# A change to a kernel

A Trainium2 kernel in raw Bass. Each change is traced through the code before it is run; then its result is given, and at the end why.

## The inputs

From the reference program:

~~~python
D_MODEL = 1024
BATCH = 1
SEQ = 256
DEPTH = 2
HEAD_DIM = 64
MIX_WIDTH = D_MODEL
MOBA_HEADS = 6
MLSTM_HEADS = 4
SWA_Q_HEADS = 6
SWA_KV_HEADS = 2
MOBA_WIDTH = MOBA_HEADS * HEAD_DIM
MLSTM_WIDTH = MLSTM_HEADS * HEAD_DIM
SWA_Q_WIDTH = SWA_Q_HEADS * HEAD_DIM
SWA_KV_WIDTH = SWA_KV_HEADS * HEAD_DIM
MOBA_BLOCK = 256
MOBA_TOPK = 3
MOBA_Q_CHUNK = 64
MLSTM_CHUNK = 64
CONV_WIDTH = 4
SWA_WINDOW = 128
ROPE_THETA = 10000.0
D_FF = 4 * D_MODEL
NORM_EPS = 1e-6
IN_SPLITS = (MOBA_WIDTH, MOBA_WIDTH, MOBA_WIDTH, SWA_Q_WIDTH, SWA_KV_WIDTH, SWA_KV_WIDTH, 2 * MLSTM_WIDTH, MLSTM_WIDTH, MLSTM_WIDTH, MLSTM_HEADS, MLSTM_HEADS)
IN_WIDTH = sum(IN_SPLITS)
GRID_W = 64
CTX_LEN = 256
N_Q_HEADS = 8
N_KV_HEADS = 2
GQA_GROUP = N_Q_HEADS // N_KV_HEADS
ATTN_WIDTH = N_Q_HEADS * HEAD_DIM
KV_WIDTH = N_KV_HEADS * HEAD_DIM
CONV_GROUPS = 4
CONV_WIDTH_2 = CONV_GROUPS * 64
CONV_K = 3
FOURIER_GROUPS = 4
FOURIER_GROUP_DIM = 64
N_BRANCHES = 3
D_FF_2 = 4 * D_MODEL
Q_BLOCK = 128
def setup_inputs(seed=0):
    out = dict(first_inputs(seed))
    for name, value in second_inputs(seed + 1).items():
        if name != "x":
            out[name + "_2"] = value
    return out
def setup_inputs(seed=0):
    import zlib
    import numpy as np
    out = dict(_drawn_inputs(seed))
    spreads = {}
    factors = {'conv_b': 4.109,
     'igate_b': 41.654,
     'mlstm_norm': 4.577,
     'moba_q_norm': 8.0,
     'moba_k_norm': 8.0,
     'swa_q_norm': 8.0,
     'swa_k_norm': 8.0,
     'swa_sinks': 3.645,
     'ctx_2': 8.0,
     'c_ctx_2': 3.045,
     'b_mod_2': 4.688,
     'g_norm1_2': 4.441,
     'g_norm2_2': 3.526,
     'g_q_2': 8.0,
     'g_k_2': 8.0}
    for name, (base, spread) in spreads.items():
        noise = np.random.default_rng([zlib.crc32(name.encode()), seed]).standard_normal(out[name].shape)
        drawn = base * np.exp(spread * noise) if base else spread * noise
        out[name] = __import__('jax').numpy.asarray(drawn.astype(out[name].dtype))
    for name, factor in factors.items():
        out[name] = (out[name] * factor).astype(out[name].dtype)
    return out
~~~

## The kernel

This version passes the check below. Parts that the changes do not touch are left out, as marked.

~~~python
from contextlib import ExitStack
import numpy as np
import concourse.bass as bass
from concourse import mybir
F32 = mybir.dt.float32
F32R = mybir.dt.float32r
ALU = mybir.AluOpType
ACT = mybir.ActivationFunctionType
AX_X = mybir.AxisListType.X
P = 128
D = 1024
KT = D // P
S = 256
NT = S // P
DEPTH = 2
# ... lines 16 to 34 left out
RAW_N, HL_N = 3, 4
# ... lines 36 to 45 left out
M_SH, M_SC, M_GT = (0, 24), (8, 32), (16, 40)
# ... lines 47 to 56 left out
        self.m_in = Slot(c, l > 0)
        self.c_in = self.m_in.next
        self.m_o = Slot(self.c_in + 12, True)
        self.c_o = self.m_o.next
        self.m_mlp = Slot(self.c_o + 4, True)
        self.c_mlp = self.m_mlp.next
# ... lines 63 to 68 left out
        self.p, self.layer, self.stream = p, (0, 0, 1)[p], (1, 0, 0)[p]
# ... lines 70 to 72 left out
        self.m_in = Slot(self.c, True)
        self.c_in = self.m_in.next
        self.m_o = Slot(self.c_in + 23, not mini)
        self.c_o = self.m_o.next
        self.m_mlp = Slot(self.c_o + 4, not mini)
        self.c_mlp = self.m_mlp.next
# ... lines 79 to 82 left out
        self.src = 3 * DEPTH + 4 * p + mini
        self.norm = 2 * DEPTH + 2 * p + mini
        self.pow = 5 * DEPTH + 3 * p + 2 * mini
        self.mlp = DEPTH + p
# ... lines 87 to 103 left out
def shape_constants():
# ... lines 105 to 109 left out
    low = np.float32(-1e30)
# ... lines 111 to 138 left out
def build(nc, a, out):
    with ExitStack() as ctx:
# ... lines 141 to 149 left out
        RAW = sb("RAW", [P, RAW_N, CW])
        HI = sb("HI", [P, HL_N, CW], F32R)
        LO = sb("LO", [P, HL_N, CW], F32R)
        X = sb("X", [P, NT, D])
        at_ah = at[0]
        AH = sb("AH", [P, KT, S], F32R)
        AL = sb("AL", [P, KT, S], F32R)
        at_yn = at[0]
        YN = sb("YN", [P, NT, D])
# ... lines 159 to 168 left out
        PAR = sb("PAR", [P, 256])
        MOD = sb("MOD", [P, DEPTH, 48, 2])
# ... lines 171 to 196 left out
        SCL = sb("SCL", [P, DEPTH, 2, KT, 2])
# ... lines 198 to 212 left out
        TMP = sb("TMP", [P, 2, 512], F32, at_pm)
# ... lines 214 to 226 left out
        TM = sb("TM", [P, 2, 512], F32, at_pt)
# ... lines 228 to 230 left out
        CTX = sb("CTX", [P, NT, D])
# ... lines 232 to 245 left out
        PS = ctx.enter_context(nc.psum_tensor("PS", [P, 8, 512], F32))
# ... lines 247 to 270 left out
        s_tp = sem("transposed")
        s_thi = sem("activation_high")
        s_tlo = sem("activation_low")
# ... lines 274 to 358 left out
        def chunks1(l):
# ... lines 360 to 366 left out
            yield tiled(w, l, 0, KT, 1536, 256), KT, 256
            yield from halves(w, l, C_LV)
            yield from mod_chunks(LAYERS[l].m_o)
            for c in (0, 512):
                yield from halves(a["w_out"], l, c)
            yield from mod_chunks(LAYERS[l].m_mlp)
            yield from mlp_chunks(a["w_up"], a["w_down"], l)
        def chunk_words(c):
            return KT * 8 if c in NARROW else CW
        def chunks2(q):
            w, l = a["w_in_2"], q.layer
            if q.mini:
                yield tiled(w, l, 0, KT, B_K, 256), KT, 256
            yield from mod_chunks(q.m_in)
            for c in (0, 256, 512, B_F):
                yield tiled(w, l, 0, KT, c, 256), KT, 256
            yield from halves(w, l, B_Q)
            yield tiled(w, l, 0, KT, B_K, 256), KT, 256
# ... lines 385 to 390 left out
            yield from mod_chunks(q.m_o)
            for j in range(2):
                yield from halves(a["w_o_2"], l, 512 * j)
            yield from mod_chunks(q.m_mlp)
# ... lines 395 to 400 stand in the diff
        @block.sync
        def _(sp):
            sp.dma_start(X[:, :, :], a["x"][0].rearrange("(t p) d -> p t d", p=P)).then_inc(s_xin, 16)
            def load(c, src, kt, n):
                sp.wait_ge(s_lo, c + 1)
                dst = RAW[:, c % RAW_N, 0:kt * n].rearrange("p (a n) -> p a n", a=kt)
                sp.dma_start(dst, src).then_inc(s_raw[c % RAW_N], 16)
            for l in range(DEPTH):
                for k, (src, kt, n) in enumerate(chunks1(l)):
                    c = LAYERS[l].m_in.c + k
                    load(c, src, kt, n)
                    if c == LAYERS[-1].c_mlp:
                        sp.wait_ge(s_src, 3 * l + 2)
                        sp.dma_start(CTX[:, :, :], a["ctx_2"][0].rearrange("(t p) d -> p t d", p=P)).then_inc(s_ctx, 16)
            for q in PASSES:
                for k, (src, kt, n) in enumerate(chunks2(q)):
                    c = q.c - q.mini + k
                    load(c, src, kt, n)
# ... lines 419 to 440 left out
        def _(act):
            def cast(dst, src):
                return nc.scalar.copy(dst, src)
            chain = [0]
            def link(ins):
                chain[0] += 1
                ins.then_inc(s_av, 1)
                act.wait_ge(s_av, chain[0])
            n_cst, n_row = [0], [0]
            def const(dst, src):
                act.dma_start(dst, src).then_inc(s_cst, 16)
                n_cst[0] += 1
            def rows(dst, src):
                act.dma_start(dst, src.partition_broadcast(P)).then_inc(s_row, 16)
# ... lines 455 to 474 left out
            def parameters():
                act.wait_ge(s_par, 1)
                cast(PAR[:, 0:120], PS[:, 6, 0:120])
                cast(PAR[:, 128:236], PS[:, 7, 0:108]).then_inc(s_parc, 1)
                act.wait_ge(s_parc, 1)
            def silu_c():
                nc.scalar.activation(SGC[:, :], PAR[:, 64:80], ACT.Sigmoid).then_inc(s_cs, 1)
                act.wait_ge(s_cs, 2)
                cast(C4[:, :, 0:2], CS[:, :, :].rearrange("p s k -> p k s")).then_inc(s_c4, 1)
            def split(c):
# ... lines 485 to 487 left out
                cast(HI[:, c % HL_N, 0:n], RAW[:, c % RAW_N, 0:n]).then_inc(s_hi, 1)
# ... lines 489 to 491 left out
            def sum_squares(src):
                for t in range(NT):
                    last = nc.scalar.activation(YN[:, t, :], src[:, t, :], ACT.Square, accum_out=SSQ[:, t:t + 1])
                last.then_inc(s_ss, 1)
            def high(n, scale=None, shift=None, steps=range(4)):
                for s in steps:
                    act.wait_ge(s_tp, n + s - steps[0] + 1)
                    dst = AH[:, 2 * s:2 * s + 2, :].rearrange("p a n -> p (a n)")
# ... lines 500 to 512 stand in the diff
                    last = cast(dst[:, t, :], PS[:, 2 * pair + t, 0:n])
                last.then_inc(s_gfree, 1)
            def spare(m, j):
                if m.here:
                    ahead(m.c + j)
            def rows_out(m, banks):
                if m.here:
                    for j in range(2):
                        act.wait_ge(s_used, m.c + 2 * j + 2 + HL_N)
                        cast(ROWS[0:4, j, :], PS[0:4, banks[j], :]).then_inc(s_mrow, 1)
                    ahead(m.c + 2)
                    ahead(m.c + 3)
            def mlp(q, c, u):
                for i in range(4):
                    for j in range(8):
                        ahead(c + 8 * i + j)
                        if j < 4:
                            act.wait_ge(s_used, c + 8 * i + j + 1 + HL_N)
                            nc.scalar.activation(RL[:, j % 2, :], PS[:, 4 + (u + j) % 2, :], ACT.Relu).then_inc(s_rl, 1)
                            act.wait_ge(s_rl, 16 * q + 4 * i + j + 1)
                            nc.scalar.activation(HIDH[:, j // 2, 2 * (j % 2):2 * (j % 2) + 2, :].rearrange("p a n -> p (a n)"),
                                                 RL[:, j % 2, :], ACT.Square).then_inc(s_hh, 1)
            for l in range(DEPTH):
                L = LAYERS[l]
                c0, g0, u0, t0, h0 = L.c_in, GR1 * l, UC1 * l, 3 * l, 12 * l
                spare(L.m_in, 0)
# ... lines 539 to 553 left out
                for k in range(12):
# ... lines 555 to 557 left out
                    if k in (1, 2):
                        act.wait_ge(s_used, c0 + k + 1 + HL_N)
# ... lines 560 to 569 left out
                    if k == 6:
# ... lines 571 to 576 left out
                        nc.scalar.activation(GT2[:, :, :], GT2[:, :, :], ACT.Exp, scale=-1.0).then_inc(s_exm, 1)
# ... lines 578 to 597 left out
                def weights_turned(j):
                    act.wait_ge(s_mt, 3 * l + j + 1)
                    cast(PTM[:, j, :, :].rearrange("p a n -> p (a n)"), PS[:, 6 + MT_BANK[j], :]).then_inc(s_mtc, 1)
# ... lines 601 to 613 left out
                for h in range(14):
# ... lines 615 to 623 left out
                    if h == 4:
                        act.wait_ge(s_qk, 2 * l + 2)
                        cast(QK[:, :, NQK, :], QK[:, :, NQK - 1, :])
                        cast(QK[:, :, NQK + 1, :], QK[:, :, NQK - 2, :]).then_inc(s_qsw, 1)
# ... lines 628 to 637 left out
                spare(L.m_o, 0)
                spare(L.m_o, 1)
                high(4 * t0 + 4)
                rows_out(L.m_o, (4, 5))
                for k in range(4):
                    ahead(L.c_o + k)
                spare(L.m_mlp, 0)
                act.wait_ge(s_gfree, g0 + 8 + 2)
                sum_squares(X)
                spare(L.m_mlp, 1)
                high(4 * t0 + 8, lambda k: PAR[:, 16 + 8 * l + k:17 + 8 * l + k])
# ... lines 649 to 657 stand in the diff
                     PS[:, 6, :].rearrange("p (a n) -> p a n", a=2)).then_inc(s_qc2, 1)
            def gate_rows(n, banks):
                act.wait_ge(s_gt, n + 1)
                cast(GTB[:, 0:512], PS[:, banks[0], :])
                cast(GTB[:, 512:1024], PS[:, banks[1], :]).then_inc(s_gtc, 1)
            for q in PASSES:
                c0, g0, R = q.c_in, q.g, CTX if q.stream else X
                act.wait_ge(s_scl, q.layer + 1)
                if q.mini:
                    act.wait_ge(s_gfree, q.g - 1 + 2)
                    sum_squares(CTX)
                    high(q.t - 4, *norm_scale(q, 0, 1))
# ... lines 670 to 672 left out
                    cast(VB[:, 2:4, :], ZN[:, :, N_V:1024])
# ... lines 674 to 676 left out
                    cast(QK2[:, :, 10, :], QK2[:, :, 9, :])
                    cast(QK2[:, :, 11, :], QK2[:, :, 8, :]).then_inc(s_qw2, 1)
                    keys_out(q.qk - 1, 3 * (q.qk - 1), 1)
                    spare(q.m_in, 0)
                else:
                    spare(q.m_in, 0)
                    act.wait_ge(s_gfree, q.g + 2)
                sum_squares(R)
                spare(q.m_in, 1)
# ... lines 686 to 688 left out
                for k in range(19):
                    ahead(c0 + k)
                    if k < 3:
                        act.wait_ge(s_used, c0 + k + 1 + HL_N)
                        cast(UB[:, k, :, :].rearrange("p a n -> p (a n)"), PS[:, 4 + (q.u + k) % 2, :]).then_inc(s_ufree, 1)
# ... lines 694 to 707 left out
                    if k == 7:
                        act.wait_ge(s_fy, q.p + 1)
                        cast(YF[:, :, :].rearrange("p a n -> p (a n)"), PS[:, 6, :]).then_inc(s_fyc, 1)
                    if k >= 8 and k % 2 == 0:
                        j = k // 2 - 4
                        act.wait_ge(s_used, c0 + k + 1 + HL_N)
# ... lines 714 to 716 left out
                    if k == 9:
                        act.wait_ge(s_qk2, q.qk + 1)
                        cast(QK2[:, :, 10, :], QK2[:, :, 9, :])
                        cast(QK2[:, :, 11, :], QK2[:, :, 8, :]).then_inc(s_qw2, 1)
# ... lines 721 to 725 left out
                    for v in units(k):
# ... lines 727 to 733 left out
                        if v >= 4:
                            h, t = divmod(v - 4, 2)
                            act.wait_ge(s_o2, q.att + v - 4 + 1 + 2)
                            cast(YA[:, t, DH * h:DH * h + DH], PS[:, 2 + v % 2, 0:DH]).then_inc(s_oe2, 1)
                act.wait_ge(s_yc, q.p + 1)
                act.wait_ge(s_fyc, q.p + 1)
                act.wait_ge(s_used, c0 + 19 + HL_N)
                cast(AH[:, 0:2, :], YC[:, :, :])
                cast(AH[:, 2:4, :], YF[:, :, :]).then_inc(s_yh, 1)
# ... lines 743 to 761 left out
            for half in range(2):
                act.wait_ge(s_gfree, LP.g + GR2 - 1 + half + 2)
                cols = slice(512 * half, 512 * half + 512)
# ... lines 765 to 767 left out
        def _(dve):
            chain = [0]
            def link(ins):
                chain[0] += 1
                ins.then_inc(s_dv, 1)
                dve.wait_ge(s_dv, chain[0])
            tt, ts, stt = nc.vector.tensor_tensor, nc.vector.tensor_scalar, nc.vector.scalar_tensor_tensor
            for s, n in ((s_lo, RAW_N), (s_used, HL_N), (s_gfree, 2), (s_ufree, 2), (s_tlo, 2), (s_qtc, 2), (s_sm, 2), (s_pt, 2), (s_pe, 2), (s_o, 2), (s_oe, 2),
                         (s_qc2, 2), (s_e2, 2), (s_t2, 2), (s_p2, 2), (s_o2, 2), (s_oe2, 2)):
                dve.sem_inc(s, n)
            def split(c):
                dve.wait_ge(s_hi, c + 1)
                n = chunk_words(c)
                tt(LO[:, c % HL_N, 0:n], RAW[:, c % RAW_N, 0:n], HI[:, c % HL_N, 0:n].bitcast(F32),
                   ALU.subtract).then_inc(s_lo, 1)
# ... lines 783 to 785 left out
            def norm(n, m, src):
                dve.wait_ge(s_ss, n + 1)
                ts(MS[:, 0:2], SSQ[:, :], 1.0 / D, EPS, ALU.mult, ALU.add).then_inc(s_ms, 1)
                dve.wait_ge(s_rs, m + 1)
# ... lines 790 to 802 stand in the diff
                src = [PS[:, 2 * half + t, :] for t in range(NT)]
                if gate is not None:
                    dve.wait_ge(s_gfree, g + 2)
                    for t in range(NT):
                        last = tt(TM[:, t, :], src[t], gate[:, cols], ALU.mult)
                    link(last)
                    src = [TM[:, t, :] for t in range(NT)]
                for t in range(NT):
                    last = tt(res[:, t, cols], src[t], res[:, t, cols], ALU.add)
# ... lines 812 to 816 left out
            def mod_out(m, banks):
                if m.here:
                    for j in range(2):
# ... lines 820 to 822 left out
                        tt(MOD[:, l, k:k + 4, :], PS[:, banks[j], 0:8].rearrange("p (c s) -> p c s", s=2),
                           PAR[:, 128 + 48 * l + k:132 + 48 * l + k].unsqueeze(2).to_broadcast((P, 4, 2)),
                           ALU.add).then_inc(s_modc, 1)
            def mlp(q, c, u, m):
                for i in range(4):
                    for j in range(8):
                        ahead(c + 8 * i + j)
                        if j < 4:
                            cols = 2 * (j % 2)
                            hid = HIDH[:, j // 2, cols:cols + 2, :].rearrange("p a n -> p (a n)")
                            dve.wait_ge(s_rl, 16 * q + 4 * i + j + 1)
                            stt(U2[:, j % 2, :], PS[:, 4 + (u + j) % 2, :], 0.0, RL[:, j % 2, :], ALU.max,
                                ALU.mult).then_inc(s_ufree, 1)
                            dve.wait_ge(s_ufree, u + 4 * i + j + 1 + 2)
                            dve.wait_ge(s_hh, 16 * q + 4 * i + j + 1)
                            tt(HIDL[:, j // 2, cols:cols + 2, :].rearrange("p a n -> p (a n)"),
                               U2[:, j % 2, :], hid.bitcast(F32), ALU.subtract).then_inc(s_hl, 1)
                        if i == 0 and j == 0:
# ... lines 841 to 847 stand in the diff
            link(ts(NSK[:, :, :], SK[:, :, :], -1.0, None, ALU.mult))
            dve.wait_ge(s_cs, 1)
            tt(CS[:, :, :].rearrange("p s k -> p (s k)"), PAR[:, 64:80], SGC[:, :], ALU.mult).then_inc(s_cs, 1)
            dve.wait_ge(s_c4, 1)
            tt(C4[:, :, 2:4], CS[:, :, :].rearrange("p s k -> p k s"), C4[:, :, 0:2].bitcast(F32),
               ALU.subtract).then_inc(s_c4, 1)
            for l in range(DEPTH):
                L = LAYERS[l]
                c0, g0, u0, t0, h0 = L.c_in, GR1 * l, UC1 * l, 3 * l, 12 * l
                if l:
# ... lines 858 to 864 stand in the diff
                def parts(r):
                    h1, h2, z, gains = runs[r]
                    return QK[:, :, h1:h2, :], z.rearrange("p t (h d) -> p t h d", d=DH), h2 - h1, gains
                def qk_squares(r):
                    q, z, n, _ = parts(r)
                    dve.wait_ge(s_sq, 2 * l + r + 1)
                    link(nc.vector.tensor_reduce(MS[:, 0:2 * n].rearrange("p (t h) -> p t h", t=NT), q, AX_X, ALU.add))
                    ts(MS[:, 0:2 * n], MS[:, 0:2 * n], 1.0 / DH, EPS, ALU.mult, ALU.add).then_inc(s_ms, 1)
                def qk_norm(r):
# ... lines 874 to 876 left out
                    link(tt(q, z, rs.to_broadcast((P, NT, n, DH)), ALU.mult))
# ... lines 878 to 881 left out
                    link(last)
                def qk_sin(r):
# ... lines 884 to 887 left out
                    link(tt(z[:, :, :, 32:64], q[:, :, :, 0:32], b, ALU.mult))
                def qk_cos(r):
# ... lines 890 to 894 left out
                    tt(q[:, :, :, 32:64], q[:, :, :, 32:64], z[:, :, :, 32:64], ALU.add).then_inc(s_qk, 1)
                def convolve(*js):
                    wc = lambda j, q: PAR[:, 80 + 16 * l + 4 * j + q:81 + 16 * l + 4 * j + q]
                    for j in js:
# ... lines 899 to 904 left out
                        last.then_inc(s_cv, 1) if j == 3 else link(last)
                zero_m, caus = CT[:, K_M:K_M + 128], CT[:, K_M + 128:K_M + 256]
                f = G8[:, :, 4:8]
                for k in range(12):
                    ahead(c0 + k)
                    if k == 1:
                        dve.wait_ge(s_gfree, g0 + 3)
                        link(tt(G8[:, :, :], Z[:, :, Z_GATE:ZW], IFB[:, l:l + 1, :].to_broadcast((P, NT, 8)), ALU.add))
                        stt(GT1[:, :, :], f, -1.0, f, ALU.mult, ALU.min).then_inc(s_ga, 1)
                        mod_out(L.m_in, (2, 3))
                    if k == 2:
                        dve.wait_ge(s_gl, l + 1)
                        stt(GT2[:, :, :], f, 0.0, GT1[:, :, :], ALU.min, ALU.subtract).then_inc(s_lf, 1)
# ... lines 918 to 925 left out
                    if k == 4:
                        dve.wait_ge(s_ufree, u0 + 2 + 2)
# ... lines 928 to 936 left out
                    if k == 6:
# ... lines 938 to 943 left out
                        tt(GT2[:, :, :], BS[:, :, :], RR[:, :, :], ALU.add).then_inc(s_mem, 1)
# ... lines 945 to 971 left out
                for h in range(13):
                    if h < 12:
# ... lines 974 to 978 left out
                        nc.vector.tensor_tensor_reduce(PM[:, h % 2, 128:384], PS[:, h % 2, 128:384], old, 1.0, -3e38,
                                                       ALU.add, ALU.max, MX[:, h % 2, 1:2]).then_inc(s_sm, 1)
                        dve.wait_ge(s_sm, h0 + h + 1 + 2)
                        if h < MOBA_H:
                            ts(NB[:, h, :], MX[:, h % 2, :], -ISC, None, ALU.mult).then_inc(s_nb, 1)
# ... lines 984 to 999 left out
                    if h == 7:
# ... lines 1001 to 1004 left out
                        link(stt(GT1[:, :, :], DEN[:, :, :], -1.0, DEN[:, :, :], ALU.mult, ALU.max))
                        link(tt(DEN[:, :, :], GT1[:, :, :], GT2[:, :, :], ALU.max))
                        link(nc.vector.reciprocal(DEN[:, :, :], DEN[:, :, :]))
                        link(tt(hm, o[:, :, :, 0:DH], DEN[:, :, :].unsqueeze(3).to_broadcast((P, NT, ML_H, DH)),
# ... lines 1009 to 1011 left out
                    if h == 9:
                        dve.wait_ge(s_hsq, l + 1)
                        link(nc.vector.tensor_reduce(MS[:, 0:8].rearrange("p (t h) -> p t h", t=NT),
                                                     CV[:, 0:2, :].rearrange("p t (h d) -> p t h d", h=ML_H), AX_X,
                                                     ALU.add))
                        ts(MS[:, 0:8], MS[:, 0:8], 1.0 / DH, EPS, ALU.mult, ALU.add).then_inc(s_ms, 1)
                    if h == 10:
                        dve.wait_ge(s_rs, 5 * l + 4)
                        link(tt(hm, hm, RS[:, 0:8].rearrange("p (t h) -> p t h", t=NT).unsqueeze(3)
                                .to_broadcast((P, NT, ML_H, DH)), ALU.mult))
                        tt(YN[:, :, MOBA_H * DH:(MOBA_H + ML_H) * DH], HM[:, :, :],
# ... lines 1023 to 1026 left out
                    if h == 12:
                        tt(SKE[:, :, :], NB[:, 6:12, :], SK[:, l, :].unsqueeze(2).to_broadcast((P, 6, 2)),
                           ALU.add).then_inc(s_ske, 1)
                dve.wait_ge(s_e, h0 + 12)
                dve.wait_ge(s_sko, l + 1)
                link(tt(SUM[:, 6:12, :], SUM[:, 6:12, :], SKE[:, :, :], ALU.add))
# ... lines 1033 to 1039 stand in the diff
                    if k == 0:
                        mod_out(L.m_o, (4, 5))
                    if k % 2:
                        add_group(L.c_o + k, k // 2)
# ... lines 1044 to 1050 stand in the diff
                    add_group(L.c_mlp + 30 + half, half)
            def norm_scales(l):
                dve.wait_ge(s_modc, 12 * l + 10)
                for n in range(2):
                    g = PAR[:, 32 + 16 * n + 8 * l:40 + 16 * n + 8 * l].unsqueeze(2).to_broadcast((P, KT, 2))
                    stt(SCL[:, l, n, :, :], MOD[:, l, M_SC[n]:M_SC[n] + 8, :], 1.0, g, ALU.add, ALU.mult)
                ts(GQ2[:, l, 0, :], GQ2[:, l, 0, :], ISC, None, ALU.mult).then_inc(s_scl, 1)
# ... lines 1058 to 1060 left out
            def head_squares(q, n, h1):
                dve.wait_ge(s_sq2, n + 1)
                w = NT * (10 - h1)
                link(nc.vector.tensor_reduce(MS[:, 0:w].rearrange("p (t h) -> p t h", t=NT), QK2[:, :, h1:10, :],
                                             AX_X, ALU.add))
                ts(MS[:, 0:w], MS[:, 0:w], 1.0 / DH, EPS, ALU.mult, ALU.add).then_inc(s_ms, 1)
            def head_norm(q, m, h1, signal):
# ... lines 1068 to 1071 left out
                link(tt(QK2[:, :, h1:10, :], z, rs.to_broadcast((P, NT, 10 - h1, DH)), ALU.mult))
                for i, (a1, a2) in enumerate(((h1, 8), (8, 10))):
                    if a1 < a2:
                        h = QK2[:, :, a1:a2, :]
                        last = tt(h, h, GQ2[:, q.layer:q.layer + 1, i:i + 1, :].to_broadcast((P, NT, a2 - a1, DH)),
                                  ALU.mult)
                last.then_inc(s_qk2, 1) if signal else link(last)
            def gate_diagonals(q, n, factor):
                gt = MOD[:, q.layer, M_GT[n]:M_GT[n] + 8, q.stream]
                last = stt(DGB[:, :, :], gt.unsqueeze(2).to_broadcast((P, 8, P)), factor,
                           IDM.unsqueeze(1).to_broadcast((P, 8, P)), ALU.mult, ALU.mult)
                last.then_inc(s_dgb, 1)
            for q in PASSES:
                c0, g0, R = q.c_in, q.g, CTX if q.stream else X
# ... lines 1086 to 1099 stand in the diff
                    if k == 0:
                        mod_out(q.m_in, (0, 2))
                    if k == 3:
                        dve.wait_ge(s_ufree, q.u + 3 + 2)
                        link(tt(CXP[:, :, 1:1 + S], UB[:, 1, :, :], UB[:, 2, :, :], ALU.mult))
                        wc = lambda j, b: PAR[:, 224 + 6 * q.layer + 2 * j + b:225 + 6 * q.layer + 2 * j + b]
                        for b in range(2):
                            last = ts(YC[:, b, :], CXP[:, b, 0:S], wc(0, b), None, ALU.mult)
                        link(last)
                    if k in (4, 5):
                        for b in range(2):
                            last = stt(YC[:, b, :], CXP[:, b, k - 3:k - 3 + S], wc(k - 3, b), YC[:, b, :], ALU.mult,
                                       ALU.add)
                        link(last)
                        if k == 5:
                            tt(YC[:, :, :], YC[:, :, :], UB[:, 0, :, :], ALU.mult).then_inc(s_yc, 1)
                    if k == 7:
                        head_squares(q, q.qk, 0)
                        head_norm(q, q.pow + 1, 0, q.stream == 1)
                    if k == 8 and q.stream == 0:
# ... lines 1120 to 1125 left out
                        link(tt(z[:, :, :, 32:64], qk[:, :, :, 0:32], b, ALU.mult))
# ... lines 1127 to 1129 left out
                        tt(qk[:, :, :, 32:64], qk[:, :, :, 32:64], z[:, :, :, 32:64], ALU.add).then_inc(s_qk2, 1)
# ... lines 1131 to 1143 left out
                tt(AL[:, 2:4, :], YF[:, :, :], AH[:, 2:4, :].bitcast(F32), ALU.subtract).then_inc(s_yl, 1)
                dve.wait_ge(s_oe2, q.att + 16 + 2)
                link(nc.vector.reciprocal(RN2[:, :, :], SM2[:, :, :]))
# ... lines 1147 to 1150 left out
                for k in range(19, 23):
                    b, halfs = ((0, (0, 1)), (1, (0, 1)), (2, (0,)), (2, (1,)))[k - 19]
                    ahead(c0 + k)
                    for half in halfs:
                        if b < 2 and half == 0:
                            dve.wait_ge(s_bg, 2 * q.p + b + 1)
                        else:
                            dve.wait_ge(s_used, c0 + k + 1 + HL_N)
                        cols = slice(512 * half, 512 * half + 512)
                        for t in range(NT):
                            ga = GA[:, t, D * b + 512 * half:D * b + 512 * half + 512]
                            dst = M2[:, t, cols] if b == 0 else TM[:, t, :]
                            last = stt(dst, ga, 1.0, PS[:, 2 * half + t, :], ALU.add, ALU.mult)
                        last.then_inc(s_gfree, 1)
                        if b > 0:
                            dve.wait_ge(s_gfree, g0 + 9 + 2 * b + half + 1 + 2)
                            for t in range(NT):
                                last = tt(M2[:, t, cols], M2[:, t, cols], TM[:, t, :], ALU.add)
                            if b == 2 and half == 1:
                                last.then_inc(s_src, 1)
# ... lines 1171 to 1181 stand in the diff
                    ahead(q.c_o + k)
                    if k == 0:
                        mod_out(q.m_o, (4, 5))
                    if k % 2:
                        add_group(q.c_o + k, k // 2, R, GTB, g0 + 15 + k // 2)
                spare(q.m_mlp, 0)
                norm(q.norm + 1, q.pow + 2, R)
# ... lines 1189 to 1195 stand in the diff
                for half in range(2):
                    add_group(q.c_mlp + 30 + half, half, R, GTB, g0 + 17 + half)
        @block.tensor
        def _(pe):
# ... lines 1200 to 1204 left out
            def transposes(source, n, src, steps=range(4), m=NO_SLOT, banks=(4, 5)):
                if m.here:
                    for j in range(3):
                        mod_chunk(m, j, banks)
                pe.wait_ge(s_src, source + 1)
                for s in range(len(steps)):
                    if m.here and s == 2:
                        mod_chunk(m, 3, banks)
                    pe.wait_ge(s_tlo, n + s + 1)
                    for k in range(2):
                        for t in range(NT):
# ... lines 1216 to 1247 stand in the diff
                        ins = mm(o, wl, ah[:, j, :], start=False, stop=j == KT - 1)
                ins.then_inc(s_used, 1)
            def group(g, c, k, n=512):
# ... lines 1251 to 1258 stand in the diff
                for k in range(4):
                    w, o = C4[:, 4 * (j % 2) + k, :], PS[0:4, banks[j // 2], :]
                    mm(o, w, hi[:, k, :], start=j % 2 == 0 and k == 0, stop=False)
                    last = mm(o, w, lo[:, k, :], start=False, stop=j % 2 == 1 and k == 3)
                last.then_inc(s_used, 1)
            def mod_columns(m, banks):
                if m.here:
                    for j in range(2):
                        pe.wait_ge(s_mrow, m.g + j + 1)
                        for k in range(4):
                            last = mm(PS[:, banks[j], 2 * k:2 * k + 2], ROWS[0:4, j, 128 * k:128 * k + 128], SEL[:, :],
                                      start=True, stop=True)
                        last.then_inc(s_mcol, 1)
# ... lines 1272 to 1282 stand in the diff
                            mod_done(m)
                    if i == 0 and q >= DEPTH:
                        pe.wait_ge(s_gtc, 2 * (q - DEPTH) + 2)
                    for j in range(4):
                        b = j // 2
                        pe.wait_ge(s_hl, 16 * q + 4 * i + 2 * b + 2)
                        tokens_out(c + 8 * i + 4 + j, c + 8 * i + 4 + j, 2 * (j % 2), 4, 512, HIDH[:, b, :, :],
                                   HIDL[:, b, :, :], i == 0 and b == 0, i == 3 and b == 1)
            for l in range(DEPTH):
                L = LAYERS[l]
# ... lines 1293 to 1300 stand in the diff
                    if j == 0:
                        mod_columns(L.m_in, (2, 3))
                mod_done(L.m_in)
                for k in range(3, 12):
                    g = g0 + (k - 1) // 2 if k < 10 else g0 + 5
                    pe.wait_ge(s_gfree, g + 1)
                    if k == 9:
                        tokens_out(c0 + 9, 9, 0, KT, 256, AH, AL, True, True)
                    else:
                        half_group(c0 + k, k, (g - g0) % 2, (k - 3) % 2 if k < 10 else k % 2)
# ... lines 1311 to 1323 left out
                pe.wait_ge(s_ufree, u0 + 2 + 2)
# ... lines 1325 to 1378 left out
                for h in range(14):
# ... lines 1380 to 1401 left out
                    if h == 6:
                        pe.wait_ge(s_v65, l + 1)
                        for n in range(ML_H):
                            o0, o1 = PS[:, 6, 65 * n:65 * n + 65], PS[:, 7, 65 * n:65 * n + 65]
                            mm(o0, PTM[:, 0, n, :], V65[:, 0, n, :], start=True, stop=True)
                            mm(o1, PTM[:, 1, n, :], V65[:, 0, n, :], start=True, stop=False)
                            last = mm(o1, PTM[:, 2, n, :], V65[:, 1, n, :], start=False, stop=True)
# ... lines 1409 to 1424 stand in the diff
                    for k in range(2):
                        for t in range(NT):
                            last = nc.tensor.transpose(PS[:, bank, 256 * k + 128 * t:256 * k + 128 * t + 128],
                                                       QK2[:, t, h + 2 * k:h + 2 * k + 2, :].rearrange("p h d -> p (h d)"),
                                                       IDM)
                    last.then_inc(s_qt2, 1)
            def gate_rows(n, banks):
                pe.wait_ge(s_dgb, n + 1)
                for j in range(2):
                    last = mm(PS[:, banks[j], :], ONES, DGB[:, 4 * j:4 * j + 4, :].rearrange("p k n -> p (k n)"),
                              start=True, stop=True)
                last.then_inc(s_gt, 1)
            for q in PASSES:
# ... lines 1438 to 1453 stand in the diff
                        mod_done(q.m_in)
                pe.wait_ge(s_gfree, g0 + 1)
                tokens_out(c0 + 3, c0 + 3, 0, KT, 256, AH, AL, True, True)
                pe.wait_ge(s_gfree, g0 + 2)
                for h in range(2):
                    half_group(c0 + 4 + h, c0 + 4 + h, 1, h)
                pe.wait_ge(s_gfree, g0 + 3)
                tokens_out(c0 + 6, c0 + 6, 0, KT, 256, AH, AL, True, True)
# ... lines 1462 to 1468 left out
                for k in range(7, 19):
                    if k % 2:
                        pe.wait_ge(s_gfree, g0 + 3 + (k - 7) // 2 + 2)
                    half_group(c0 + k, c0 + k, 0, (k - 7) % 2)
# ... lines 1473 to 1485 left out
                    for v in units(k):
# ... lines 1487 to 1500 left out
                        if v >= 4:
# ... lines 1502 to 1504 left out
                            for j in range(n // 128):
                                last = mm(PS[:, 2 + v % 2, 0:DH], PTS[:, v % 2, 128 * j:128 * j + 128],
                                          VB[:, j + 2 * q.stream, DH * (h // 4):DH * (h // 4) + DH],
# ... lines 1508 to 1511 left out
                for b in range(2):
                    c = c0 + 19 + b
                    arrived(c)
                    hi, lo = slot(c, 2, D)
                    for half in range(2):
                        pe.wait_ge(s_gfree, g0 + 9 + 2 * b + half + (2 if b == 0 and half == 0 else 1))
                        for t in range(NT):
                            for j in range(2):
                                o, cols = PS[:, 2 * half + t, :], slice(512 * half, 512 * half + 512)
                                th, tl = (w[:, 2 * b + j, 128 * t:128 * t + 128] for w in (AH, AL))
                                mm(o, th, hi[:, j, cols], start=j == 0, stop=False)
                                mm(o, th, lo[:, j, cols], start=False, stop=False)
                                last = mm(o, tl, hi[:, j, cols], start=False, stop=j == 1)
# ... lines 1525 to 1531 stand in the diff
                    tokens_out(c, c, 2 * half, 4, 512, AH[:, 4:8, :], AL[:, 4:8, :], True, True)
# ... lines 1533 to 1553 stand in the diff
          "w_mod_2", "b_mod_2", "g_norm1_2", "g_norm2_2", "w_in_2", "w_conv_2", "g_q_2", "g_k_2", "w_conv_out_2",
          "w_four_out_2", "w_attn_out_2", "w_o_2", "w_ff1_2", "w_ff2_2"]
def kernel(**inputs):
    import concourse.bacc as bacc
# ... lines 1558 to 1573 left out
~~~

## The check

Each version is built for the chip and then run in the instruction-level simulator with its race detector on. The run must end, and the outputs must be finite and agree with the reference within bounds. A version can fail by a data race, a semaphore race, a deadlock, NaN or inf, wrong values, a read of memory that it has not written, or a refusal by the build. The simulator fills memory that was never written with NaN and refuses most reads of bytes that still belong to an earlier tile.

## Change 1, to the kernel above

~~~diff
--- before.py
+++ after.py
@@ -395,6 +395,11 @@
             yield from mlp_chunks(a["w_ff1_2"], a["w_ff2_2"], l)
         LP = PASSES[-1]
         NCH = LP.end
+        def vector_scales(s, shift):
+            return shift is None or s % 2 == 1
+        def norm_scale(q, n, stream):
+            return (lambda k: SCL[:, q.layer, n, k, stream:stream + 1],
+                    lambda k: MOD[:, q.layer, M_SH[n] + k, stream:stream + 1])
         def units(k):
             return range(2 * (k - 10), 2 * (k - 10) + (4 if k == 18 else 2)) if k >= 10 else ()
         block = ctx.enter_context(nc.Block())
@@ -500,13 +505,18 @@
                     if scale is None:
                         cast(dst, PS[:, 6 + s % 2, :]).then_inc(s_thi, 1)
                         continue
+                    whole = vector_scales(s, shift)
+                    out = dst if whole else TMP[:, s % 2, :]
                     for j in range(2):
-                        last = nc.scalar.activation(TMP[:, s % 2, 256 * j:256 * j + 256],
+                        last = nc.scalar.activation(out[:, 256 * j:256 * j + 256],
                                                     PS[:, 6 + s % 2, 256 * j:256 * j + 256], ACT.Identity,
                                                     scale=scale(2 * s + j),
                                                     bias=0.0 if shift is None else shift(2 * s + j))
-                    link(last)
-                    cast(dst, TMP[:, s % 2, :]).then_inc(s_thi, 1)
+                    if whole:
+                        last.then_inc(s_thi, 1)
+                    else:
+                        link(last)
+                        cast(dst, TMP[:, s % 2, :]).then_inc(s_thi, 1)
             def copy_group(pair, c, dst, n):
                 act.wait_ge(s_used, c + 1 + HL_N)
                 for t in range(NT):
@@ -649,9 +659,6 @@
                 rows_out(L.m_mlp, (0, 2))
                 mlp(l, L.c_mlp, u0 + 2)
             act.wait_ge(s_ctx, 16)
-            def norm_scale(q, n, stream):
-                return (lambda k: SCL[:, q.layer, n, k, stream:stream + 1],
-                        lambda k: MOD[:, q.layer, M_SH[n] + k, stream:stream + 1])
             def keys_out(qk, j, ctx):
                 act.wait_ge(s_qt2, j + 1)
                 cast(KTB[:, :, S * ctx:S * ctx + S],
@@ -790,13 +797,26 @@
                 for t in range(NT):
                     last = ts(YN[:, t, :], src[:, t, :], RS[:, t:t + 1], None, ALU.mult)
                 last.then_inc(s_src, 1)
-            def low(n, scaled, steps=range(4)):
+            def low(n, scale=None, shift=None, steps=range(4)):
                 for s in steps:
+                    d = 2 * s
+                    hi = AH[:, d:d + 2, :].rearrange("p a n -> p (a n)").bitcast(F32)
+                    lo = AL[:, d:d + 2, :].rearrange("p a n -> p (a n)")
+                    full = PS[:, 6 + s % 2, :] if scale is None else TMP[:, s % 2, :]
+                    if scale is not None and shift is not None and vector_scales(s, shift):
+                        dve.wait_ge(s_tp, n + s - steps[0] + 1)
+                        for j in range(2):
+                            last = ts(TMP[:, s % 2, 256 * j:256 * j + 256], PS[:, 6 + s % 2, 256 * j:256 * j + 256],
+                                      scale(d + j), shift(d + j), ALU.mult, ALU.add)
+                        link(last)
                     dve.wait_ge(s_thi, n + s - steps[0] + 1)
-                    full = TMP[:, s % 2, :] if scaled else PS[:, 6 + s % 2, :]
-                    tt(AL[:, 2 * s:2 * s + 2, :].rearrange("p a n -> p (a n)"), full,
-                       AH[:, 2 * s:2 * s + 2, :].rearrange("p a n -> p (a n)").bitcast(F32),
-                       ALU.subtract).then_inc(s_tlo, 1)
+                    if scale is not None and shift is None:
+                        for j in range(2):
+                            last = stt(lo[:, 256 * j:256 * j + 256], PS[:, 6 + s % 2, 256 * j:256 * j + 256],
+                                       scale(d + j), hi[:, 256 * j:256 * j + 256], ALU.mult, ALU.subtract)
+                        last.then_inc(s_tlo, 1)
+                    else:
+                        tt(lo, full, hi, ALU.subtract).then_inc(s_tlo, 1)
             def add_group(c, half, res=X, gate=None, g=None):
                 dve.wait_ge(s_used, c + 1 + HL_N)
                 cols = slice(512 * half, 512 * half + 512)
@@ -841,7 +861,7 @@
                             mod_out(m, (0, 2))
             norm(0, 0, X)
             split(0)
-            low(0, True)
+            low(0, lambda k: PAR[:, k:k + 1])
             for c in range(1, SPLIT_LEAD):
                 split(c)
             dve.wait_ge(s_row, 16 * N_ROWS)
@@ -858,7 +878,7 @@
                     spare(L.m_in, 0)
                     norm(2 * l, 5 * l, X)
                     spare(L.m_in, 1)
-                    low(4 * t0, True)
+                    low(4 * t0, lambda k: PAR[:, 8 * l + k:8 * l + k + 1])
                     spare(L.m_in, 2, 3)
                 runs = ((0, 12, Z[:, :, 0:768], ((0, 6), (6, 12))),
                         (12, NQK, Z[:, :, C_SQ:C_SV], ((12, 18), (18, 20))))
@@ -1033,7 +1053,7 @@
                 dve.wait_ge(s_oe, h0 + 12 + 2)
                 divide(DH * (MOBA_H + ML_H), 6).then_inc(s_src, 1)
                 spare(L.m_o, 0, 1)
-                low(4 * t0 + 4, False)
+                low(4 * t0 + 4)
                 spare(L.m_o, 2, 3)
                 for k in range(4):
                     ahead(L.c_o + k)
@@ -1044,7 +1064,7 @@
                 spare(L.m_mlp, 0)
                 norm(2 * l + 1, 5 * l + 4, X)
                 spare(L.m_mlp, 1)
-                low(4 * t0 + 8, True)
+                low(4 * t0 + 8, lambda k: PAR[:, 16 + 8 * l + k:17 + 8 * l + k])
                 spare(L.m_mlp, 2, 3)
                 mlp(l, L.c_mlp, u0 + 2, L.m_mlp)
                 for half in range(2):
@@ -1086,14 +1106,14 @@
                 if q.mini:
                     norm_scales(1)
                     norm(q.norm - 1, q.pow - 2, CTX)
-                    low(q.t - 4, True)
+                    low(q.t - 4, *norm_scale(q, 0, 1))
                     ahead(q.c - 1)
                     head_squares(q, q.qk - 1, 8)
                     head_norm(q, q.pow - 1, 8, True)
                 spare(q.m_in, 0)
                 norm(q.norm, q.pow, R)
                 spare(q.m_in, 1)
-                low(q.t, True)
+                low(q.t, *norm_scale(q, 0, q.stream))
                 spare(q.m_in, 2, 3)
                 for k in range(19):
                     ahead(c0 + k)
@@ -1171,11 +1191,11 @@
                             else:
                                 link(last)
                     if k == 19:
-                        low(q.t + 4, False, (2, 3))
+                        low(q.t + 4, steps=(2, 3))
                 dve.wait_ge(s_src, q.src + 3)
                 gate_diagonals(q, 0, 0.5)
                 spare(q.m_o, 0, 1)
-                low(q.t + 6, False)
+                low(q.t + 6)
                 spare(q.m_o, 2, 3)
                 dve.wait_ge(s_gtc, 2 * q.p + 1)
                 for k in range(4):
@@ -1189,7 +1209,7 @@
                 dve.wait_ge(s_gfree, g0 + 17 + 2)
                 gate_diagonals(q, 1, 1.0)
                 spare(q.m_mlp, 1)
-                low(q.t + 10, True)
+                low(q.t + 10, *norm_scale(q, 1, q.stream))
                 spare(q.m_mlp, 2, 3)
                 mlp(q.mlp, q.c_mlp, q.u + 3, q.m_mlp)
                 dve.wait_ge(s_gtc, 2 * q.p + 2)
@@ -1216,32 +1236,37 @@
                             last = nc.tensor.transpose(PS[:, 6 + s % 2, 256 * k + 128 * t:256 * k + 128 * t + 128],
                                                        src[:, t, 128 * (2 * s + k):128 * (2 * s + k) + 128], IDM)
                     last.then_inc(s_tp, 1)
-                return n + len(steps)
-            def split_done(steps):
-                pe.wait_ge(s_tlo, steps + 2)
+                return n
+            def tile_split(n, j):
+                if n is not None and j % 2 == 0:
+                    pe.wait_ge(s_tlo, n + j // 2 + 1 + 2)
             def arrived(c):
                 pe.wait_ge(s_lo, c + 1 + RAW_N)
             def slot(k, kt, n):
                 hi = HI[:, k % HL_N, 0:kt * n].rearrange("p (a n) -> p a n", a=kt)
                 lo = LO[:, k % HL_N, 0:kt * n].rearrange("p (a n) -> p a n", a=kt)
                 return hi, lo
-            def tokens_out(c, k, bank, kt, n, ah, al, first, last):
+            def tokens_out(c, k, bank, kt, n, ah, al, first, last, ts=None, tile=0):
                 arrived(c)
                 hi, lo = slot(k, kt, n)
                 for t in range(NT):
                     o = PS[:, bank + t, 0:n]
                     for j in range(kt):
+                        if t == 0:
+                            tile_split(ts, tile + j)
                         th, tl = ah[:, j, 128 * t:128 * t + 128], al[:, j, 128 * t:128 * t + 128]
                         mm(o, th, hi[:, j, :], start=first and j == 0, stop=False)
                         mm(o, th, lo[:, j, :], start=False, stop=False)
                         ins = mm(o, tl, hi[:, j, :], start=False, stop=last and j == kt - 1)
                 ins.then_inc(s_used, 1)
-            def features_out(c, k, bank, ah, al):
+            def features_out(c, k, bank, ah, al, ts=None):
                 arrived(c)
                 hi, lo = slot(k, KT, 256)
                 for q in range(2):
                     o = PS[:, bank, 256 * q:256 * q + 256]
                     for j in range(KT):
+                        if q == 0:
+                            tile_split(ts, j)
                         wh, wl = hi[:, j, 128 * q:128 * q + 128], lo[:, j, 128 * q:128 * q + 128]
                         mm(o, wh, ah[:, j, :], start=j == 0, stop=False)
                         mm(o, wh, al[:, j, :], start=False, stop=False)
@@ -1251,8 +1276,9 @@
                 pe.wait_ge(s_gfree, g + 1)
                 for h in range(2):
                     half_group(c + h, k + h, g % 2, h, n)
-            def half_group(c, k, pair, h, n=512):
-                tokens_out(c, k, 2 * pair, 4, n, AH[:, 4 * h:4 * h + 4, :], AL[:, 4 * h:4 * h + 4, :], h == 0, h == 1)
+            def half_group(c, k, pair, h, n=512, ts=None):
+                tokens_out(c, k, 2 * pair, 4, n, AH[:, 4 * h:4 * h + 4, :], AL[:, 4 * h:4 * h + 4, :], h == 0, h == 1,
+                           ts, 4 * h)
             def mod_chunk(m, j, banks):
                 arrived(m.c + j)
                 hi, lo = slot(m.c + j, 4, 512)
@@ -1272,11 +1298,12 @@
             def mod_done(m):
                 if m.here:
                     pe.wait_ge(s_modc, m.g + 2)
-            def mlp(q, c, u, m):
+            def mlp(q, c, u, m, ts):
                 for i in range(4):
                     for j in range(4):
                         pe.wait_ge(s_ufree, u + 4 * i + j + 1)
-                        features_out(c + 8 * i + j, c + 8 * i + j, 4 + (u + j) % 2, AH, AL)
+                        features_out(c + 8 * i + j, c + 8 * i + j, 4 + (u + j) % 2, AH, AL,
+                                     ts if i == 0 and j == 0 else None)
                         if i == 0 and j == 0:
                             mod_columns(m, (0, 2))
                         if i == 0 and j == 1:
@@ -1293,8 +1320,8 @@
                 c0, g0, u0, t0, h0 = L.c_in, GR1 * l, UC1 * l, 3 * l, 12 * l
                 pe.wait_ge(s_ufree, u0 + 2)
                 pe.wait_ge(s_gfree, g0 + 2)
-                split_done(transposes(t0, 4 * t0, YN, m=L.m_in, banks=(2, 3)))
-                tokens_out(c0, 0, 0, KT, 8, AH, AL, True, True)
+                ts = transposes(t0, 4 * t0, YN, m=L.m_in, banks=(2, 3))
+                tokens_out(c0, 0, 0, KT, 8, AH, AL, True, True, ts)
                 for j in range(2):
                     pe.wait_ge(s_ufree, u0 + j + 1)
                     features_out(c0 + 1 + j, 1 + j, 4 + j, AH, AL)
@@ -1409,16 +1436,16 @@
                         last.then_inc(s_mo, 1)
                 pe.wait_ge(s_oe, h0 + 12 + 2)
                 pe.wait_ge(s_c4, 2)
-                split_done(transposes(t0 + 1, 4 * t0 + 4, YN, m=L.m_o))
+                ts = transposes(t0 + 1, 4 * t0 + 4, YN, m=L.m_o)
                 pe.wait_ge(s_gfree, g0 + 6 + 1)
-                half_group(L.c_o, L.c_o, 0, 0)
+                half_group(L.c_o, L.c_o, 0, 0, ts=ts)
                 mod_columns(L.m_o, (4, 5))
-                half_group(L.c_o + 1, L.c_o + 1, 0, 1)
+                half_group(L.c_o + 1, L.c_o + 1, 0, 1, ts=ts)
                 mod_done(L.m_o)
                 group(g0 + 7, L.c_o + 2, L.c_o + 2)
                 pe.wait_ge(s_gfree, g0 + 8 + 2)
-                split_done(transposes(t0 + 2, 4 * t0 + 8, YN, m=L.m_mlp, banks=(0, 2)))
-                mlp(l, L.c_mlp, u0 + 2, L.m_mlp)
+                ts = transposes(t0 + 2, 4 * t0 + 8, YN, m=L.m_mlp, banks=(0, 2))
+                mlp(l, L.c_mlp, u0 + 2, L.m_mlp, ts)
             def turn_heads(n, steps):
                 for j, (h, bank) in enumerate(steps):
                     pe.wait_ge(s_qc2, n + j + (2 if len(steps) == 1 or j == 2 else 1))
@@ -1438,16 +1465,16 @@
                 c0, g0 = q.c_in, q.g
                 qt0 = 3 * q.p + (1 if q.mini else 0)
                 if q.mini:
-                    split_done(transposes(q.src - 1, q.t - 4, YN))
+                    ts = transposes(q.src - 1, q.t - 4, YN)
                     pe.wait_ge(s_gfree, g0 - 1 + 2)
-                    tokens_out(q.c - 1, q.c - 1, 2, KT, 256, AH, AL, True, True)
+                    tokens_out(q.c - 1, q.c - 1, 2, KT, 256, AH, AL, True, True, ts)
                     pe.wait_ge(s_qw2, q.qk)
                     turn_heads(qt0 - 1, ((8, 6),))
                 pe.wait_ge(s_gfree, g0 + 2)
-                split_done(transposes(q.src, q.t, YN, m=q.m_in, banks=(0, 2)))
+                ts = transposes(q.src, q.t, YN, m=q.m_in, banks=(0, 2))
                 for k in range(3):
                     pe.wait_ge(s_ufree, q.u + k + 1)
-                    features_out(c0 + k, c0 + k, 4 + (q.u + k) % 2, AH, AL)
+                    features_out(c0 + k, c0 + k, 4 + (q.u + k) % 2, AH, AL, None if k else ts)
                     if k == 0:
                         mod_columns(q.m_in, (0, 2))
                     if k == 1:
@@ -1525,7 +1552,7 @@
                         last.then_inc(s_used if half else s_bg, 1)
                     if b == 0:
                         ts = transposes(q.src + 1, q.t + 4, YA, (2, 3))
-                split_done(ts)
+                tile_split(ts, 2)
                 for half in range(2):
                     pe.wait_ge(s_gfree, g0 + 13 + half + 1)
                     c = c0 + 21 + half
@@ -1533,21 +1560,19 @@
                 ts = transposes(q.src + 2, q.t + 6, M2, m=q.m_o)
                 pe.wait_ge(s_gfree, g0 + 15 + 2)
                 gate_rows(2 * q.p, (2, 3))
-                split_done(ts)
                 for half in range(2):
                     if half == 1:
                         pe.wait_ge(s_gtc, 2 * q.p + 1)
                     pe.wait_ge(s_gfree, g0 + 15 + half + 1)
                     for h in range(2):
-                        half_group(q.c_o + 2 * half + h, q.c_o + 2 * half + h, half, h)
+                        half_group(q.c_o + 2 * half + h, q.c_o + 2 * half + h, half, h, ts=None if half else ts)
                         if half == 0 and h == 0:
                             mod_columns(q.m_o, (4, 5))
                 mod_done(q.m_o)
                 pe.wait_ge(s_gfree, g0 + 17 + 2)
                 ts = transposes(q.src + 3, q.t + 10, YN, m=q.m_mlp, banks=(0, 2))
                 gate_rows(2 * q.p + 1, (1, 3))
-                split_done(ts)
-                mlp(q.mlp, q.c_mlp, q.u + 3, q.m_mlp)
+                mlp(q.mlp, q.c_mlp, q.u + 3, q.m_mlp, ts)
 N_CONST, N_ROWS = 12, 10
 INPUTS = ["x", "ln1", "w_in", "conv_w", "conv_b", "igate_b", "fgate_b", "mlstm_norm", "moba_q_norm", "moba_k_norm",
           "swa_q_norm", "swa_k_norm", "swa_sinks", "w_out", "ln2", "w_up", "w_down", "c_2", "ctx_2", "c_ctx_2",
~~~

### Trace

1. Hunks in order.
 - `vector_scales` and `norm_scale` move or appear at build scope. Of the tensors they name SCL and MOD only.
 - `high`: where `whole`, ACT writes AH straight from PS banks 6/7; otherwise it goes through TMP as before. It increments s_thi.
 - The local `norm_scale` in the ACT block goes.
 - `low`: new arguments. DVE may compute TMP itself from PS after s_tp, or form AL with `stt` from PS. It increments s_tlo.
 - Seven `low` call sites in the layers and passes take lambdas or `norm_scale`; the unscaled ones use `low(n)` or `steps=(2, 3)`.
 - PE: `transposes` returns n, and `split_done` becomes `tile_split` inside `tokens_out`, `features_out` and `half_group`. `mlp` gains `ts`. All transposition call sites change; s_tlo waits move.

2. Who computes what? With `shift is None`, `vector_scales` is true for s = 0..3, so ACT writes AH with scale and no TMP, and DVE takes the `stt` branch: PS * scale - hi. With a shift, s = 0 and 2 keep the old path through TMP[:, 0], and s = 1 and 3 have ACT write AH and DVE write TMP[:, 1]. With `scale is None` both sides use the old path. The sides agree in all cases.

3. s_thi counts. Each `high` step still increments once: the cast, `last.then_inc` of the second activation, or the linked cast. ScalarE is strict FIFO, so the second activation's completion covers the first. Each `low` step increments s_tlo once, on its last instruction, after both halves. Four steps give four increments, as before.

4. tile_split counts. s_tlo starts at 2 through `dve.sem_inc`. For tile j the wait is n + j//2 + 1 + 2.
 - j = 0: n + 3, that is, step 0 done.
 - j = 4: n + 5, step 2 done.
 - j = 6: n + 6, the old `split_done(n + 4)` value.
 `half_group` passes tile 0 for h = 0 and 4 for h = 1, so h = 1 waits n + 5 and n + 6. AH[:, 4:8] is written by steps 2 and 3, which fits. In the attention branch only steps 2 and 3 ran, and `tile_split(ts, 2)` gives n + 4, equal to the old n + 2 + 2. Later matmuls with no ts follow one that reached j = 6 in PE program order.

5. Does `t == 0` or `q == 0` leave a hole? The t = 0 sweep visits all j before t = 1 begins, so the second sweep reads tiles already waited for. `mod_columns(L.m_o, (4, 5))` now runs between the two half groups, possibly before steps 2 and 3 of `low` finish. It waits `s_mrow` for each j, and `rows_out` increments that after ACT's reads of the bank it will write; banks 4/5 are not 6/7. That is ordered.

6. Could a loop of waits form? PE now waits `arrived(c)` ahead of s_tlo. All four transposes are issued by then, so ACT's `high` and DVE's `low` need nothing from the following matmul, and DVE's splits stand in the same order as before. The first matmul group's s_used still needs both conditions, as it did. No cycle arises. In `gate_rows(2 * q.p, (2, 3))` nothing is changed.

7. Reuse of banks 6/7. Transposes for s wait s_tlo at n + s + 1, hence for `low` of s - 2. DVE's new `ts` precedes that increment and is linked; the `stt` carries it. ACT's read precedes s_thi, which DVE awaits before s_tlo. PE's overwrite is ordered after both readers. Bank 6 in `turn_heads` of the mini pass follows `tokens_out(..., ts)`, which waited for step 3.

8. TMP. ACT writes TMP[:, 0] at s = 0, 2; its s = 2 write follows s_tp of step 2, which needed s_tlo of step 0, closing the WAR with DVE's read. TMP[:, 1] is now DVE's alone, and `link(last)` stands between its write and the `tt` reading it. The s = 3 rewrite follows s = 1 through s_tp. TMP sits at `at_pm`, and other tenants are in left-out lines. Their order against TMP is not traced here.

9. New DVE reads of SCL and MOD as pointer scalars: the Trainium skill's Vector page warns that a same-engine read after write is not safe by program order. Who orders SCL, written by DVE's own `stt` in `norm_scales`? ACT runs `act.wait_ge(s_scl, q.layer + 1)` before `sum_squares`, and DVE's `norm` waits `s_ss`, which ACT raises later. For the mini pass `norm_scales(1)` precedes `norm(q.norm - 1, ...)`, whose s_ss wait closes it equally. MOD shifts: columns 0..7 and 24..31 lie within the first ten groups of four, and `dve.wait_ge(s_modc, 12 * l + 10)` covers columns 0..39.

10. PAR as scalar in the `stt` for `low(0, ...)`: ACT writes it in `parameters`, waits s_parc, then uses it in `high`. DVE reads after s_thi, so it is ordered. Layer columns 8l + k and 16 + 8l + k match the printed ACT lambda for ln2; the ln1 one on ACT is left out.

11. Operand rules. `ts` takes one PSUM input and two [P, 1] fp32 scalars of one dtype. `stt` takes one PSUM and one SBUF tensor, writing AL in F32R as before. ACT writes F32R into AH with Identity, and `cast` wrote F32R there too. All are legal.

12. Values: DVE rounds the product and then the sum; ACT uses a fused multiply-add. The gap is about an fp32 ulp, carried into AL, so hi + lo still equals DVE's full value to fp32 order. That is far below any useful bound.

13. Do ACT and DVE now meet in one bank? For s = 1 and s = 3 with a shift, ACT's activation and DVE's `ts` both wait only s_tp at n + s + 1 and both read PS[:, 7, :]. No semaphore separates them. The Trainium skill's PSUM page says two engines reading one bank and quadrant at once collide on silicon, reads against reads included. In memory terms, though, neither writes, so no result depends on their order. Whether the simulator reports a pair of reads is not shown by the code. The writer on each side, PE, is ordered.

14. Weighing: counts, scopes, waits and operands close. The riskiest new access is DVE's `ts` read of bank 7 beside ACT's; its data is fixed by `dve.wait_ge(s_tp, ...)` before and by s_tlo after. If the checker counts two reads as a bank conflict, B would come first. A race detector ordinarily needs a write, so a pass is forecast, with that reservation.

Verdict before the run: it passes the check (chance of passing: 75 in 100).

### Result

The version failed with a data race.

~~~text
PsumBankConflict: PSUM bank conflict (core 0): DVE READ(PS) and the earlier Activation READ(PS) both use PSUM bank 7, partitions 0-31, and nothing orders them: the earlier instruction is Activation instruction #422 and engine DVE is only synchronized with Activation instructions through #420.
Prior Instruction I-1710 : ACT Activation out=[dt.float32r@AH_53_set+768:[[2048, 128], [1, 256]]] in=[dt.float32@PS_set+3840:[[4096, 128], [1, 256]], dt.float32@MOD_63_set+7:[[192, 128], [1, 1]], dt.float32@SCL_90_set+7:[[64, 128], [1, 1]], 0] func=ActivationFunctionType.Identity  update:S[activation_high]++1
Current Instruction I-4172 : DVE TensorScalarPtr wait:S[transposed]>=26 out=[dt.float32@TMP_104_set+512:[[1024, 128], [1, 256]]] in=[dt.float32@PS_set+3584:[[4096, 128], [1, 256]], dt.float32@SCL_90_set+5:[[64, 128], [1, 1]], dt.float32@MOD_63_set+5:[[192, 128], [1, 1]]] op0=AluOpType.mult reverse0=False op1=AluOpType.add reverse1=False apply_transpose=False is_tensor_scalar_addr=False is_scalar_tensor_tensor=False is_tensor_tensor_scan=False negate_second_output=False 
~~~

## Trying a fix

Step 13 found it. SCL+7 and MOD+7 are ACT's k = 3, SCL+5 and MOD+5 DVE's k = 2, both step s = 1, stream 1. DVE's wait for transposed >= 26 covers PE's write only. Waiting s_thi first orders ACT's #422; the other branches already wait it.

~~~diff
--- before.py
+++ after.py
@@ -804,11 +804,10 @@
                     lo = AL[:, d:d + 2, :].rearrange("p a n -> p (a n)")
                     full = PS[:, 6 + s % 2, :] if scale is None else TMP[:, s % 2, :]
+                    dve.wait_ge(s_thi, n + s - steps[0] + 1)
                     if scale is not None and shift is not None and vector_scales(s, shift):
-                        dve.wait_ge(s_tp, n + s - steps[0] + 1)
                         for j in range(2):
                             last = ts(TMP[:, s % 2, 256 * j:256 * j + 256], PS[:, 6 + s % 2, 256 * j:256 * j + 256],
                                       scale(d + j), shift(d + j), ALU.mult, ALU.add)
                         link(last)
-                    dve.wait_ge(s_thi, n + s - steps[0] + 1)
                     if scale is not None and shift is None:
                         for j in range(2):
~~~

ACT raises s_thi after both its reads of bank 7 and after its own s_tp wait, so DVE's read now follows ACT's reads and PE's write. ACT needs nothing from DVE within the step, so no cycle arises, and the counts stay the same. DVE still computes TMP[:, 1] itself. The remaining risk is a later conflict, hidden so far, such as a left-out tenant of TMP's bytes or the earlier PE matmuls. Chance of passing: 86 in 100.

The patched version passed the check.

The run confirms that waiting for `s_thi` before DVE's `ts` removes the conflict, and that nothing it hid fails the check; the patched version was not run on a chip. The patch cures the fault. It gives up the overlap of DVE's `ts` with ACT's activations on the same bank, while the rest of the change stays. The `stt` and unscaled `tt` reads already followed `s_thi`, so no further place needs mending.

## Why change 1 failed

The rule comes from the message and from the Trainium skill's PSUM page: two engines' unordered reads of one bank and quadrant are a conflict. Before the change a scaled step had one reader of the bank, ACT, and DVE read `TMP`; in an unscaled step DVE read PSUM only after `s_thi`.

A chip would be harmed whenever the reads overlap. That page measured ScalarE-read against VectorE-read: error 1004, and mostly wrong data. This kernel on a chip is not run.

The trace in hindsight. Step 13 found the exact pair and cited the page that counts reads against reads. It then set that aside with "neither writes, so no result depends on their order", and step 14 added "A race detector ordinarily needs a write". Neither was checked. The PSUM page says colliding readers mostly get wrong data, so the result does depend on the overlap. The result reports this PSUM bank conflict as a data race. Step 14's "counts, scopes, waits and operands close" is false of the waits. The printed waits and the page that step 13 cites were enough to find the hazard; that the simulator reports a pair of reads is shown only by the run.

Step 7 ordered PE's overwrite after both readers, which is correct, but did not ask about the readers against each other.

Step 1 miscounts: six scaled `low` calls take lambdas or `norm_scale`, not seven, and three are unscaled. It also says that all transposition call sites change, but the diff leaves the lines of three `transposes` calls as they were (`q.src + 1`, `q.src + 2` and `q.src + 3`).

To carry over. When a change gives a second engine its own read of a PSUM bank, look for a wait that orders it against the first engine's read of the same bank and quadrant. Two engines' reads there that share only a producer's semaphore, with nothing else to order them, are already a conflict; no write is needed.
